# A change to a kernel

A Trainium2 kernel in raw Bass. Each change is traced through the code before it is run; then its result is given, and at the end why.

## The inputs

From the reference program:

~~~python
D_MODEL = 1024
BATCH = 1
SEQ = 1024
DEPTH = 1
D_HEAD = 64
H_SB = 8
H_DSA = 8
H_IDX = 8
D_IDX = 32
SB_W = H_SB * D_HEAD
DSA_W = H_DSA * D_HEAD
IDX_QW = H_IDX * D_IDX
IN_COLS = 3 * SB_W + 3 * DSA_W + IDX_QW + D_IDX + H_IDX + 2 * D_MODEL
D_FF = 4 * D_MODEL
N_META = 16
BLOCK_Q = 128
K_SEL_MAX = 256
ROPE_THETA = 500000.0
RMS_EPS = 1e-6
kernel_name = "hybrid_stickbreak_dsa_gated"
_drawn_inputs = setup_inputs
def setup_inputs(seed: int = 0) -> dict:
    key = jax.random.key(seed)
    ks = jax.random.split(key, 16)
    nrm = lambda k, shape, scale: jax.random.normal(k, shape, jnp.float32) * scale
    return {
        "x": nrm(ks[0], (BATCH, SEQ, D_MODEL), 1.0),
        "meta_tokens": nrm(ks[1], (N_META, D_MODEL), 1.0),
        "w_in": nrm(ks[2], (DEPTH, D_MODEL, IN_COLS), D_MODEL ** -0.5),
        "b_gate": nrm(ks[3], (DEPTH, 2 * D_MODEL), 0.1),
        "w_branch_sb": nrm(ks[4], (DEPTH, SB_W, D_MODEL), SB_W ** -0.5),
        "w_branch_dsa": nrm(ks[5], (DEPTH, DSA_W, D_MODEL), DSA_W ** -0.5),
        "w_out": nrm(ks[6], (DEPTH, D_MODEL, D_MODEL), D_MODEL ** -0.5),
        "g_mix_pre": 1.0 + nrm(ks[7], (DEPTH, D_MODEL), 0.02),
        "g_mix_post": 1.0 + nrm(ks[8], (DEPTH, D_MODEL), 0.02),
        "w_mlp_in": nrm(ks[9], (DEPTH, D_MODEL, D_FF), D_MODEL ** -0.5),
        "w_mlp_out": nrm(ks[10], (DEPTH, D_FF, D_MODEL), D_FF ** -0.5),
        "g_mlp_pre": 1.0 + nrm(ks[11], (DEPTH, D_MODEL), 0.02),
        "g_mlp_post": 1.0 + nrm(ks[12], (DEPTH, D_MODEL), 0.02),
    }
def setup_inputs(seed=0):
    import zlib
    import numpy as np
    out = dict(_drawn_inputs(seed))
    spreads = {}
    factors = {'g_mix_post': 30.502, 'g_mlp_pre': 38.498, 'g_mlp_post': 63.238}
    for name, (base, spread) in spreads.items():
        noise = np.random.default_rng([zlib.crc32(name.encode()), seed]).standard_normal(out[name].shape)
        drawn = base * np.exp(spread * noise) if base else spread * noise
        out[name] = __import__('jax').numpy.asarray(drawn.astype(out[name].dtype))
    for name, factor in factors.items():
        out[name] = (out[name] * factor).astype(out[name].dtype)
    return out
~~~

## The kernel

This version passes the check below. Parts that the changes do not touch are left out, as marked.

~~~python
import itertools
from contextlib import ExitStack
import numpy as np
import concourse.bass as bass
from concourse import mybir
F32, F32R, BF16, I32 = mybir.dt.float32, mybir.dt.float32r, mybir.dt.bfloat16, mybir.dt.int32
ALU, ACT = mybir.AluOpType, mybir.ActivationFunctionType
ds = bass.ds
P = 128
D = 1024
SEQ = 1024
META = 16
T = META + SEQ
KT = D // P
H, DH = 8, 64
HI, DI = 8, 32
# ... lines 17 to 22 left out
HALF = 512
# ... lines 24 to 33 left out
UNITS = [("iA", 0), ("iB", 0), ("iC", 0), ("rq", 0), ("rk", 0)]
# ... lines 35 to 41 left out
THIRDS = [(0, 348), (348, 696), (696, T)]
HALVES = [(META, META + HALF), (META + HALF, T)]
CHUNK = [(u, c0, c1) for u, (kind, p) in enumerate(UNITS) for c0, c1 in (HALVES if kind in ("iB", "rq", "q", "nq", "g") else THIRDS)]
NC_ALL = len(CHUNK)
FIRST_CHUNK = [min(n for n in range(NC_ALL) if CHUNK[n][0] == u) for u in range(U_BRANCH)]
LAST_CHUNK = [max(n for n in range(NC_ALL) if CHUNK[n][0] == u) for u in range(U_BRANCH)]
NC_STEP = FIRST_CHUNK[U_STEP]
ROPE_NO = {n: k for k, n in enumerate(n for n in range(NC_ALL) if UNITS[CHUNK[n][0]][0] in ROPED)}
LO_NO = {n: k for k, n in enumerate(n for n in range(NC_ALL) if UNITS[CHUNK[n][0]][0] not in ("v", "g"))}
CPU = {"iA": LAST_CHUNK[0] + 1}
STORES = []
for n_ in range(NC_ALL):
    kind_ = UNITS[CHUNK[n_][0]][0]
    dmas_ = {"iA": 8, "iC": 4, "v": 1, "g": 1}.get(kind_, 2)
    STORES.append(dmas_ + (STORES[n_ - 2] if n_ >= 2 else 0))
def even_chunks(keys):
    n = -(-keys // HALF)
# ... lines 59 to 69 left out
def pair_of(j):
    t, g, i = JOBS[j]
    return 4 * g + next(n for n, p in enumerate(PAIRS) if i in p)
# ... lines 73 to 76 left out
def pieces(g):
    h, cuts = 8 * g, []
    for n, (start, halves) in enumerate(((5, 2), (7, 1), (9, 2), (11, 1))):
# ... lines 80 to 100 left out
TPN, TP_BANK = {}, []
def tp_take(key, j):
    ring = (4, 5, 6) if j < NJ // 2 + 2 else (4, 5, 6, 0)
    TPN[key] = len(TP_BANK)
    TP_BANK.append(min(ring, key=lambda b: max([n for n, x in enumerate(TP_BANK) if x == b], default=-1)))
# ... lines 106 to 119 left out
SB_NO = {n_: k_ for k_, n_ in enumerate(SB_GROUPS)}
# ... lines 121 to 123 left out
TP_PREV = [max([m_ for m_ in range(n_) if TP_BANK[m_] == b_], default=None) for n_, b_ in enumerate(TP_BANK)]
# ... lines 125 to 137 left out
cost_ = lambda n: 3 * (CHUNK[n][2] - CHUNK[n][1]) * 0.4435
# ... lines 139 to 153 left out
STARTS = [[CHUNK[n_][0] for part_ in parts_ for n_, k_ in part_ if k_ == 0 and FIRST_CHUNK[CHUNK[n_][0]] == n_] for parts_ in FILL]
END_STEP = {CHUNK[n_][0]: j_ for j_ in range(NJ + 5) for part_ in ENDS[j_] for n_ in part_}
# ... lines 156 to 168 left out
USE = {job_: k_ for k_, job_ in enumerate(FIRST)}
def raw_no(j, odd):
    return 4 * (j // 2) + 2 * odd + j % 2
COPY_NO = {job_: k_ for k_, job_ in enumerate(x_ for x_ in FIRST if x_[0] in (1, 6, 5))}
ADD_NO = {job_: k_ for k_, job_ in enumerate(x_ for x_ in FIRST if x_[0] in (2, 7, 3))}
SQUARES = []
for k_, (p_, j_) in enumerate(FIRST):
# ... lines 176 to 179 left out
SQ_NO = {job_: k_ for k_, job_ in enumerate(SQUARES)}
# ... lines 181 to 193 left out
O_W = 16512
O_END = 229312
O_CONST = O_W + 6 * 4096
O_XA = O_CONST + 4608
# ... lines 198 to 211 left out
assert O_OST + 2048 <= O_END
def build(nc, x, meta, w_units, b_gate, g_pre, g_post, g_mlp_pre, g_mlp_post, ident, strict, fill,
          rope_i, rope_d, out):
    with ExitStack() as ctx:
        def at(name, shape, dt, off):
            return nc.alloc_sbuf_tensor_at(name, shape, dt, offset=off)
        def sem(name):
            return ctx.enter_context(nc.semaphore(name))
        def psum(stack, name, shape):
            return stack.enter_context(nc.psum_tensor(name, shape, F32))
        def scratch(name, *shape):
            return nc.dram_tensor(name, shape, F32, kind="Internal").ap()
        q_d, k_d = [scratch(f"q_d{t}", 2, H * DH, SEQ) for t in range(2)], [scratch(f"k_d{t}", 2, H * DH, T) for t in range(2)]
        v_d, iq_d, ik_d = scratch("v_d", 2 * H * DH, T), scratch("iq_d", 2, HI * DI, SEQ), scratch("ik_d", 2, DI, T)
        def head_rows(d, half, g):
            if g < H:
                return d[SB][half, g * DH:(g + 1) * DH, :]
            return d[DS][half].rearrange("(d h) t -> h d t", h=H)[g - H]
        g_d, o_d = scratch("g_d", 2 * D, SEQ), scratch("o_d", H, 2 * DH, SEQ)
        h1_d = nc.dram_tensor("h1_d", (SEQ, D), F32, kind="Internal").ap()
        w_raw = at("w_raw", [P, 2, KT, P], F32, O_W)
        w_hi = at("w_hi", [P, 2, KT, P], F32R, O_W + 8192)
        w_lo = at("w_lo", [P, 2, KT, P], F32R, O_W + 16384)
        idf = at("idf", [P, P], F32, O_CONST)
        idb = at("idb", [P, P], BF16, O_CONST + 512)
        strict_b = at("strict_b", [P, P], BF16, O_CONST + 768)
        fill_f = at("fill_f", [P, P], F32, O_CONST + 1024)
        strict_f = at("strict_f", [P, P], F32, O_CONST + 1536)
        bg = at("bg", [P, 2 * KT], F32, O_CONST + 2048)
        small = at("small", [P, 512], F32, O_CONST + 2560)
        x_hi = at("x_hi", [P, KT, T], F32R, O_XA)
        x_lo = at("x_lo", [P, KT, T], F32R, O_XA + KT * T * 4)
# ... lines 244 to 250 stand in the diff
        def round_unit(act, v, s, use):
            act.wait_ge(raw_landed[s], (use + 1) * 16)
            act.copy(w_hi[:, s], w_raw[:, s]).then_inc(hi_done, 1)
        def rest_unit(pool, v, s):
            pool.wait_ge(hi_done, v + 1)
            pool.tensor_tensor(w_lo[:, s], w_raw[:, s], w_hi[:, s].bitcast(F32), ALU.subtract).then_inc(lo_done, 1)
        def unit_mm(pe, s, a_hi, a_lo, outs, kts=range(KT), a_of=lambda kt: kt, before=None):
            kts = list(kts)
            for kt in kts:
                if before:
                    before(kt)
                for n, (w, a) in enumerate(((w_hi, a_hi), (w_hi, a_lo), (w_lo, a_hi))):
                    for o, c0, c1 in outs:
                        mm = pe.matmul(o, w[:, s, kt, :], a[:, a_of(kt), c0:c1], start=(kt == kts[0] and n == 0),
                                       stop=(kt == kts[-1] and n == 2))
            return mm
        xs = at("xs", [P, NT, D], F32, O_SEL)
        xn = at("xn", [P, 2, D], F32, O_SEL + NT * D * 4)
# ... lines 269 to 274 stand in the diff
            xn_done, t_done, h_done, l_done, cast_done = (sem("n_" + n) for n in ("xn", "t", "hi", "lo", "cast"))
            block = st.enter_context(nc.Block())
            def rows(c):
                return LAST if c == NT - 1 else P
            @block.sync
            def _(sp):
                def load_x(c):
                    if c == 0:
                        sp.dma_start(xs[0:META, 0], meta).then_inc(x_in[0], 16)
                        sp.dma_start(xs[META:P, 0], x[0:P - META, :]).then_inc(x_in[0], 16)
                    else:
                        sp.dma_start(xs[0:rows(c), c], x[c * P - META:c * P - META + rows(c), :]).then_inc(x_in[c], 16)
                load_x(0)
                sp.dma_start(g_bc[:], g_pre.broadcast_to([P, D])).then_inc(g_in, 16)
                load_x(1)
# ... lines 290 to 297 stand in the diff
            @block.scalar
            def _(act):
                act.activation(small[:, 30:31], nc.const_aps.tensor(1.0, (P, 1), F32), ACT.Sqrt)
                def first(c):
                    r, s = rows(c), c % 2
                    act.wait_ge(x_in[c], 32 if c == 0 else 16)
                    act.activation(junk1[0:r], xs[0:r, c], ACT.Square, accum_out=small[0:r, s:s + 1]).then_inc(sq_done, 1)
                    act.wait_ge(var_done, c + 1)
                    act.activation(small[0:r, 4 + s:5 + s], small[0:r, 2 + s:3 + s], ACT.Sqrt).then_inc(std_done, 1)
                def second(c):
                    r, s = rows(c), c % 2
                    act.wait_ge(t_done, c + 1)
                    act.copy(x_hi[:, :, c * P:c * P + r], tps[s][:, :, 0:r]).then_inc(h_done, 1)
                first(0)
# ... lines 312 to 319 stand in the diff
                dve.wait_ge(g_in, 16)
                def first(c):
                    r, s = rows(c), c % 2
                    dve.wait_ge(sq_done, c + 1)
                    dve.tensor_scalar(small[0:r, 2 + s:3 + s], small[0:r, s:s + 1], 1.0 / D, EPS, ALU.mult, ALU.add).then_inc(var_done, 1)
                    dve.wait_ge(std_done, c + 1)
                    dve.reciprocal(small[0:r, 6 + s:7 + s], small[0:r, 4 + s:5 + s]).then_inc(r_done, 1)
                    dve.wait_ge(r_done, c + 1)
                    dve.wait_ge(t_done, c - 1) if c >= 2 else None
                    dve.scalar_tensor_tensor(xn[0:r, s], xs[0:r, c], small[0:r, 6 + s:7 + s], g_bc[0:r], ALU.mult, ALU.mult).then_inc(xn_done, 1)
                def second(c):
                    r, s = rows(c), c % 2
                    cols = slice(c * P, c * P + r)
                    dve.wait_ge(h_done, c + 1)
                    dve.tensor_tensor(x_lo[:, :, cols], tps[s][:, :, 0:r], x_hi[:, :, cols].bitcast(F32), ALU.subtract).then_inc(l_done, 1)
                first(0)
                for c in range(1, NT):
                    first(c)
                    second(c - 1)
                second(NT - 1)
                dve.wait_ge(const_in, 48)
                dve.tensor_copy(strict_b[:], strict_f[:]).then_inc(cast_done, 1)
# ... lines 342 to 347 stand in the diff
                    pe.wait_ge(xn_done, c + 1)
                    if c >= 2:
                        pe.wait_ge(l_done, c - 1)
# ... lines 351 to 356 stand in the diff
                    rest_unit(pool, v, v)
        stage_hi = at("stage_hi", [P, 2, HALF], F32R, O_STAGE)
        stage_lo = at("stage_lo", [P, 2, HALF], F32R, O_STAGE + 4096)
        o_raw = [at(f"o_raw{s}", [P, SEQ], F32, O_STAGE + 4096 * s) for s in range(2)]
        q_st = [at(f"q_st{s}", [P, SEQ], F32R, O_QK + s * QK_SET) for s in range(2)]
        k_hi = [at(f"k_hi{s}", [P, T], F32R, O_QK + s * QK_SET + 4096) for s in range(2)]
        k_lo = [at(f"k_lo{s}", [P, T], F32R, O_QK + s * QK_SET + 4096 + 4 * T) for s in range(2)]
        v_raw = at("v_raw", [P, T // 2 + 8], F32, O_VRAW)
        v_hl = at("v_hl", [P, 2, NT, 2 * DH], F32R, O_V)
        a_buf = at("a_buf", [P, 3, T], F32, O_A)
        n_buf = at("n_buf", [P, 2, T + 1], F32, O_N)
        pt_hi = [at(f"pt_hi{n}", [P, (PT_A, PT_B)[n]], F32R, O_PT + 4 * PT_A * n) for n in range(2)]
        pt_lo = [at(f"pt_lo{n}", [P, (PT_A, PT_B)[n]], F32R, O_PT + 4 * (PT_A + PT_B) + 4 * PT_A * n) for n in range(2)]
        o_st = at("o_st", [P, 2, 2 * P], F32, O_OST)
        o_pair = [at(f"o_pair{p}", [P, SEQ], F32, O_XA + (KT + 4 + p) * SEQ * 4) for p in range(4)]
        r_wide = at("r_wide", [P, SEQ], F32, O_SEL)
        r_last = at("r_last", [P, SEQ], F32, O_STAGE + 4096)
        sc = at("sc", [P, STOT], F32, O_SC)
        sel_tmp = at("sel_tmp", [P, T], F32, O_SEL)
        o_hi = at("o_hi", [P, KT, SEQ], F32R, O_XA)
        o_lo = at("o_lo", [P, KT, SEQ], F32R, O_XA + KT * SEQ * 4)
        rp_cos = at("rp_cos", [P, T], F32, O_A)
        rp_sin = at("rp_sin", [P, T], F32, O_A + 4 * T)
        rp_t1 = at("rp_t1", [P, HALF], F32, O_A + 8 * T)
        rp_t2 = at("rp_t2", [P, HALF], F32, O_A + 8 * T + 2048)
        qi = [at(f"qi{h}", [P, SEQ], F32R, off) for h, off in enumerate(
            [O_N, O_N + 4096, O_V, O_V + 4096, O_PT + 4 * T + 8192] + [O_QK + QK_SET + 4096 * k for k in range(3)])]
        ki = at("ki", [P, T], F32R, O_PT)
        relu_b = at("relu_b", [P, 4, HALF], F32, O_PT + 4 * T)
        rp_swp = at("rp_swp", [P, HALF], F32, O_PT + 4 * T + 12288)
        w_t = at("w_t", [HI, SEQ], F32, O_SEL)
        w_tok = at("w_tok", [P, NB * HI], F32, O_PT + 4 * T + 14336)
        NS = NB - 1
        neg, sgn, thr_n = st_bits[:, 0:NS], st_bits[:, 7:14], st_bits[:, 14:21]
        cur, cand, cnt, keep = st_bits[:, 21:28], st_bits[:, 28:35], st_bits[:, 35:42], st_bits[:, 42:49]
        need, thr = st_bits[:, 50:57], st_bits[:, 57:64]
# ... lines 393 to 399 stand in the diff
            qi_in = [sem(f"f_qiin{h}") for h in range(HI)]
            s_ready, s_relu, s_acc, search_op = (sem("f_" + n) for n in ("sready", "srelu", "sacc", "search"))
            q_in, v_in = [sem("f_qin0"), sem("f_qin1")], sem("f_vin")
            n_one, z_tp = sem("f_none"), sem("f_ztp")
            z_ready, zs_used, zd_used = sem("f_z"), sem("f_zsused"), sem("f_zdused")
            scan_done, a_done, exp_done, recip = (sem("f_" + n) for n in ("scan", "a", "exp", "recip"))
            tp_ready, tp_hi, tp_free = sem("f_tp"), sem("f_tphi"), sem("f_tpfree")
            sb_hi, sb_lo = sem("f_sbhi"), sem("f_sblo")
            pv_done, o_free, r_spread = sem("f_pv"), sem("f_ofree"), sem("f_rspread")
            o_spilled = [sem("f_ospill0"), sem("f_ospill1")]
            or_in, or_sum, or_hi, or_lo = sem("f_orin"), sem("f_orsum"), sem("f_orhi"), sem("f_orlo")
            top_done = sem("f_top")
            op_hi, op_lo = sem("f_ophi"), sem("f_oplo")
            def pt_of(buf, j, tiles):
                k, i, m = pair_of(j), JOBS[j][2], len(tiles)
                if m == 1:
                    return buf[k % 2][:, pt_at(i, tiles[0][0]):pt_at(i, tiles[0][0]) + P].rearrange("p (c k) -> p c k", c=1)
                at0 = 2 * P * tiles[0][0]
                width = (PT_A, PT_B)[k % 2]
                whole = buf[k % 2][:, 0:width - P].rearrange("p (c b k) -> p c b k", b=2, k=P)
                assert at0 + 2 * P * m <= width - P and pt_at(i, tiles[-1][0]) < width - P
                return whole[:, tiles[0][0]:tiles[0][0] + m, i % 2, :]
            def o_part(k):
                return bk[7 if k < 4 * H or k % 2 == 0 else 1][:, 0:2 * P]
            def pair_cols(k):
                e, o = PAIRS[k % 4]
                return slice(e * P, (o + 1) * P)
            def sum_col(j):
                t, g, i = JOBS[j]
                return 128 + 16 * ((g - H) // 2) + 2 * i + g % 2
            block = st.enter_context(nc.Block())
            @block.sync
            def _(sp):
                def store(n):
                    u, c0, c1 = CHUNK[n]
# ... lines 435 to 440 left out
                    sp.wait_ge(hi_evac, n + 1)
                    for half, src in ((0, hi), (1, lo)):
                        if half == 1:
                            if kind in ("v", "g"):
                                break
                            sp.wait_ge(lo_evac, LO_NO[n] + 1)
# ... lines 447 to 540 left out
            def _(pool):
                def rest_chunk(n):
                    u = CHUNK[n][0]
                    if n in LO_NO:
                        b, w = n % 2, CHUNK[n][2] - CHUNK[n][1]
                        pool.wait_ge(hi_evac, n + 1)
                        pool.tensor_tensor(stage_lo[:, b, 0:w], stage_lo[:, b, 0:w].bitcast(F32), stage_hi[:, b, 0:w].bitcast(F32),
                                           ALU.subtract).then_inc(lo_evac, 1)
                    if n == LAST_CHUNK[u]:
                        rest_unit(pool, u + 2, u % 2)
                def rest_turned(j):
                    for k, tiles in enumerate(groups(JOBS[j][2])[:2]):
# ... lines 553 to 577 left out
            def _(pe):
                def bank_read(n):
                    kind = UNITS[CHUNK[n][0]][0]
                    if kind in ("v", "g") or n >= NC_STEP:
                        pe.wait_ge(hi_evac, n + 1)
                    elif kind in ROPED:
                        pe.wait_ge(rope_t1, ROPE_NO[n] + 1)
                    else:
                        pe.wait_ge(lo_evac, LO_NO[n] + 1)
                def project(n, kt):
                    u, c0, c1 = CHUNK[n]
                    b, s = n % 2, u % 2
                    if kt == 0:
                        if n == FIRST_CHUNK[u]:
                            pe.wait_ge(lo_done, u + 1)
                        if n >= 2:
                            bank_read(n - 2)
                    for k, (w, a) in enumerate(((w_hi, x_hi), (w_hi, x_lo), (w_lo, x_hi))):
                        mm = pe.matmul(pj[b][:, 0:c1 - c0], w[:, s, kt, :], a[:, kt, c0:c1], start=kt == 0 and k == 0,
                                       stop=kt == KT - 1 and k == 2)
                    if kt == KT - 1:
                        mm.then_inc(pj_done, 1)
                def index_score(m):
# ... lines 601 to 605 left out
                    pe.matmul(bk[2 + m % 4][:, 0:c1 - c0], qi[h][:, i * P:(i + 1) * P], ki[:, c0:c1], start=True,
# ... lines 607 to 614 left out
                def values(g):
                    pe.wait_ge(v_in, 32 * (g + 1))
                    for half in range(2):
# ... lines 618 to 620 left out
                        for m in range(5 - half):
                            at0 = META + (m - 1) * P if half == 0 else m * P
                            cols = slice(0, META) if (half, m) == (0, 0) else slice(at0, at0 + P)
                            mm = pe.transpose(bk[TP_BANK[n]][0:cols.stop - cols.start, m * DH:(m + 1) * DH], v_raw[row:row + DH, cols],
                                              idf[row:row + DH, row:row + DH])
                        mm.then_inc(tp_ready, 1)
                def scores(j):
# ... lines 628 to 632 left out
                    for m, (c0, c1) in enumerate(ZCH[i]):
# ... lines 634 to 638 left out
                        dst = bk[2 + z % 2][:, 0:c1 - c0]
                        masked = t == SB and c1 == keys
                        pe.matmul(dst, q, k_hi[s][:, c0:c1], start=True, stop=False)
                        mm = pe.matmul(dst, q, k_lo[s][:, c0:c1], start=False, stop=not masked)
                        if masked:
                            mm = pe.matmul(dst[:, c1 - c0 - P:c1 - c0], idb[:], strict_b[:], start=False, stop=True)
                        mm.then_inc(z_ready, 1)
                def turn(j):
# ... lines 647 to 651 left out
                    for k, tiles in enumerate(groups(i)):
                        n = TPN["p", j, k]
                        turn_bank(n)
                        for m, (slot, r, col) in enumerate(tiles):
                            mm = pe.transpose(bk[TP_BANK[n]][0:r, m * P:(m + 1) * P], a_buf[:, j % 3, col:col + r], idf[:])
                        mm.then_inc(tp_ready, 1)
                def turn_sums(p):
                    pe.wait_ge(r_spread, p + 1)
                    for half in range(2):
                        n = TPN["r", p, half]
                        turn_bank(n)
                        for m in range(4):
                            i = 4 * half + m
                            mm = pe.transpose(bk[TP_BANK[n]][:, m * P:(m + 1) * P], r_wide[:, i * P:(i + 1) * P], idf[:])
                        mm.then_inc(tp_ready, 1)
                def product(k, slots):
                    g, (e, o) = k // 4, PAIRS[k % 4]
                    hi, lo = pt_hi[k % 2], pt_lo[k % 2]
                    first, last = slots[0] == 0, slots[-1] == o + 1
                    if first and k == 4 * H + 1:
                        bank_read(NC_ALL - 2 + (1 + NC_ALL) % 2)
                    elif first and k:
                        pe.wait_ge(o_free, k if k <= 4 * H else k - 1)
                    for slot in slots:
                        for i in (e, o):
                            if slot % 4 == 0 and slot < i + 2:
                                n = TPN["p", 8 * g + BLOCKS.index(i), slot // 4]
                                if n in SB_NO:
                                    pe.wait_ge(sb_lo, SB_NO[n] + 1)
                                else:
                                    pe.wait_ge(tp_free, DVE_NO[n] + 1)
                        r = META if slot == 0 else P
                        if slot <= e + 1:
                            dst, cols = o_part(k), slice(2 * P * slot, 2 * P * slot + 2 * P)
                        else:
                            dst, cols = o_part(k)[:, P:2 * P], slice(pt_at(o, slot), pt_at(o, slot) + P)
                        for w in (hi, lo):
                            mm = pe.matmul(dst, v_hl[0:r, g % 2, slot, :], w[0:r, cols], start=slot == 0 and w is hi,
                                           stop=slot == o + 1 and w is lo)
                    if last:
# ... lines 692 to 698 stand in the diff
                                mm = pe.transpose(bk[7][:, i * HI:(i + 1) * HI], w_t[:, i * P:(i + 1) * P], idf[0:HI, 0:HI])
                            mm.then_inc(wt_t, 1)
                        for m in INDEX_AT[n][kt]:
                            if m == 0:
                                pe.wait_ge(ki_in, 64)
                            index_score(m)
                pe.wait_ge(s_relu, HI * NCH)
                pe.wait_ge(z_tp, 3)
                values(0)
                for j in range(NJ + 5):
                    if j < NJ:
                        scores(j)
                    for k, slots in PRODUCTS[j][0]:
                        product(k, slots)
                    for n, kt in FILL[j][0]:
                        project(n, kt)
                    if 2 <= j < NJ + 2:
                        turn(j - 2)
                    if j % NB == 4 and j // NB + 1 < 2 * H:
                        values(j // NB + 1)
                    if j in PAIR_AT:
                        turn_sums(PAIR_AT.index(j))
                    for n, kt in FILL[j][1]:
                        project(n, kt)
                    for k, slots in PRODUCTS[j][1]:
                        product(k, slots)
            def value_parts(g, half, n, part):
                d, m = slice(DH * part, DH * part + DH), 5 - half
                src = bk[TP_BANK[n]][:, 0:m * DH].rearrange("p (c d) -> p c d", c=m)
                return (slice(None), g % 2, slice(5 * half, 5 * half + m), d), src
            @block.scalar
            def _(act):
                def evacuate(n):
                    u, c0, c1 = CHUNK[n]
                    kind, p = UNITS[u]
                    b, w = n % 2, c1 - c0
                    act.wait_ge(pj_done, n + 1)
                    if kind in ROPED:
# ... lines 737 to 739 left out
                        act.copy(rp_swp[0:64, 0:w], pj[b][64:P, 0:w])
                        act.copy(rp_swp[64:P, 0:w], pj[b][0:64, 0:w]).then_inc(swapped, 1)
                    if n >= 2:
                        act.wait_ge(stored[b], 16 * STORES[n - 2])
                    if kind in ROPED:
                        act.wait_ge(rope_r, ROPE_NO[n] + 1)
                        act.copy(stage_hi[:, b, 0:w], rp_t1[:, 0:w]).then_inc(hi_evac, 1)
                    elif kind == "v":
                        act.copy(stage_hi[:, b, 0:w].bitcast(F32), pj[b][:, 0:w]).then_inc(hi_evac, 1)
                    elif kind == "g":
                        act.activation(stage_hi[:, b, 0:w].bitcast(F32), pj[b][:, 0:w], ACT.Sigmoid, bias=bg[:, p:p + 1]).then_inc(hi_evac, 1)
                    else:
                        if kind == "iC":
                            m0 = max(c0, META)
                            act.copy(w_t[:, m0 - META:c1 - META], pj[b][96:96 + HI, m0 - c0:w])
                        if u >= U_STEP:
                            act.copy(stage_lo[:, b, 0:w].bitcast(F32), pj[b][:, 0:w])
                        act.copy(stage_hi[:, b, 0:w], pj[b][:, 0:w]).then_inc(hi_evac, 1)
                    if n == LAST_CHUNK[u]:
                        round_unit(act, u + 2, u % 2, (u + 2) // 2)
                def relu(m):
# ... lines 761 to 764 left out
                    act.activation(relu_b[:, m % 4, 0:c1 - c0], bk[2 + m % 4][:, 0:c1 - c0], ACT.Relu).then_inc(s_relu, 1)
                def sticks(j):
                    t, g, i = JOBS[j]
                    keys = KEYS[i]
                    for m, (c0, c1) in enumerate(ZCH[i]):
                        z = Z_END[j] - len(ZCH[i]) + m
                        src = bk[2 + z % 2][:, 0:c1 - c0]
# ... lines 772 to 789 left out
                def round_weights(j):
                    t, g, i = JOBS[j]
                    for k, tiles in enumerate(groups(i)):
# ... lines 793 to 796 left out
                        src = bk[TP_BANK[n]][:, 0:m * P].rearrange("p (c k) -> p c k", c=m)
# ... lines 798 to 833 left out
                for n in range(NC_STEP):
                    for kt in range(KT):
                        for m in INDEX_AT[n][kt]:
# ... lines 837 to 865 left out
            def _(dve):
                def rotate(n):
                    u, c0, c1 = CHUNK[n]
# ... lines 869 to 874 left out
                    if r:
                        dve.wait_ge(lo_evac, LO_NO[n])
                    dve.tensor_tensor(rp_t1[:, 0:w], pj[b][:, 0:w], rp_cos[:, c0:c1], ALU.mult).then_inc(rope_t1, 1)
# ... lines 878 to 881 left out
                def rest(n):
                    u, c0, c1 = CHUNK[n]
# ... lines 884 to 887 left out
                    if kind in ROPED:
                        rotate(n)
                        dve.wait_ge(hi_evac, n + 1)
                        dve.tensor_tensor(stage_lo[:, b, 0:w], rp_t1[:, 0:w], stage_hi[:, b, 0:w].bitcast(F32), ALU.subtract).then_inc(lo_evac, 1)
                    else:
                        dve.wait_ge(hi_evac, n + 1)
                        dve.tensor_tensor(stage_lo[:, b, 0:w], pj[b][:, 0:w], stage_hi[:, b, 0:w].bitcast(F32), ALU.subtract).then_inc(lo_evac, 1)
# ... lines 895 to 904 left out
                def select():
# ... lines 906 to 920 left out
                    for j, b in enumerate(range(1, NB)):
# ... lines 922 to 928 left out
                    for j, b in enumerate(range(1, NB)):
# ... lines 930 to 933 left out
                    for j, b in enumerate(range(1, NB)):
# ... lines 935 to 937 left out
                    for bit in reversed(range(BITS)):
# ... lines 939 to 941 left out
                        for j, b in enumerate(range(1, NB)):
# ... lines 943 to 953 left out
                    for j, b in enumerate(range(1, NB)):
# ... lines 955 to 957 left out
                    for j, b in enumerate(range(1, NB)):
# ... lines 959 to 965 left out
                    for j, b in enumerate(range(1, NB)):
# ... lines 967 to 1002 left out
                def logits(j):
# ... lines 1004 to 1010 left out
                    for m, (c0, c1) in enumerate(ZCH[i]):
# ... lines 1012 to 1017 left out
                        dve.tensor_tensor_reduce(n_buf[:, s, c0:c1], bk[2 + z % 2][:, 0:c1 - c0], mask,
# ... lines 1019 to 1023 left out
                def scale_pair(p):
# ... lines 1025 to 1028 left out
                    for half in range(2):
                        n = TPN["r", p, half]
                        src, cols = bk[TP_BANK[n]][:], slice(half * HALF, (half + 1) * HALF)
# ... lines 1032 to 1036 left out
                def rest_weights(j):
                    t, g, i = JOBS[j]
                    for k, tiles in enumerate(groups(i)):
# ... lines 1040 to 1043 left out
                        dve.tensor_tensor(pt_of(pt_lo, j, tiles), bk[TP_BANK[n]][:, 0:m * P].rearrange("p (c k) -> p c k", c=m), pt_of(pt_hi, j, tiles).bitcast(F32),
# ... lines 1045 to 1056 left out
                for n in range(NC_STEP):
                    for kt in range(KT):
                        if n == W_AT and kt == 0:
                            dve.wait_ge(wt_t, 1)
                            dve.tensor_copy(w_tok[:], bk[7][:, 0:NB * HI]).then_inc(wt_done, 1)
                            dve.wait_ge(wt_done, 1)
                        for m in INDEX_AT[n][kt]:
# ... lines 1064 to 1066 left out
                for q in range(3):
                    dve.memset(bk[4 + q][:], 0.0).then_inc(z_tp, 1)
                for q in range(2):
                    dve.memset(n_buf[:, q, T:T + 1], 1.0).then_inc(n_one, 1)
                dve.wait_ge(n_one, 2)
                rest_values(0)
                search, spent, due = select(), 0.0, 0.0
                for j in range(NJ + 6):
                    if 1 <= j < NJ + 1 and JOBS[j - 1][0] == SB:
                        stick(j - 1)
                    if j > NJ // 2 and j % 16 == 0:
                        reciprocals((j - NJ // 2) // 16 - 1)
                    if j < NJ and JOBS[j][0] == DS:
                        logits(j)
                    if j < NJ + 5:
                        for n in ENDS[j][0]:
                            rest(n)
                    due += SEARCH[j][0]
                    while spent < due:
                        spent += next(search, 1e9)
                    if 2 <= j < NJ + 2:
                        rest_weights(j - 2)
                    for k in (OUT_AT[j - 1] if j else ()):
                        if k >= 4 * H:
                            add_bottom(k)
                    if j % NB == 4 and j // NB + 1 < 2 * H:
                        rest_values(j // NB + 1)
                    if j in PAIR_AT:
                        scale_pair(PAIR_AT.index(j))
                    if j < NJ + 5:
                        for n in ENDS[j][1]:
                            rest(n)
                    due += SEARCH[j][1]
                    while spent < due:
                        spent += next(search, 1e9)
        gate = at("gate", [P, 2, 2, SEQ], F32, O_BACK)
        gated = at("gated", [P, 2, 2, SEQ], F32, O_BACK + 16384)
        m_hi = at("m_hi", [P, KT, SEQ], F32R, O_RB)
        m_lo = at("m_lo", [P, KT, SEQ], F32R, O_RB + KT * SEQ * 4)
        O_TOP = O_RB + 2 * KT * SEQ * 4
        f_d = scratch("f_d", FF // 2, 7, P, HALF)
        raw3 = at("raw3", [P, D], F32, O_TOP)
        raw_ring = [raw3[:]] + [w_raw[:, s].rearrange("p k n -> p (k n)") for s in (U_OUT % 2, (U_OUT + 1) % 2)]
        ring_in = [sem(f"t_raw{r}") for r in range(3)]
        V0 = U_OUT + 2
        def load_ring(sp, v):
            sp.wait_ge(lo_done, v - 2)
            r = (v - V0) % 3
            sp.dma_start(raw_ring[r], w_units[v * P:(v + 1) * P, :]).then_inc(ring_in[r], 16)
        def wide(name, off):
            return at(name, [P, D], F32R, off)
        row_hi = [w_hi[:, (U_OUT + k) % 2].rearrange("p k n -> p (k n)") for k in range(2)]
        row_lo = [w_lo[:, (U_OUT + k) % 2].rearrange("p k n -> p (k n)") for k in range(2)]
        row_hi += [wide(f"row_hi{k}", O_XA + (k - 2) * 8192)[:] for k in range(2, KT)]
        row_lo += [wide(f"row_lo{k}", O_XA + (k - 2) * 8192 + 4096)[:] for k in range(2, KT)]
        O_SLOTS, O_MH, O_ML = O_XA + 49152, O_RB, O_RB + KT * SEQ * 4
        HT = KT // 2
        gb = at("gb", [P, 2, D], F32, O_SEL)
        rr, nn = at("rr", [P, 2, D], F32, O_BACK), at("nn", [P, 2, D], F32, O_BACK + 8192)
        t2_raw, t3_raw = (at(n, [P, HT, HALF], F32, O_BACK + 16384 + 8192 * i) for i, n in enumerate(("t2_raw", "t3_raw")))
        m_raw = at("m_raw", [P, KT, SEQ], F32, O_ML)
        t_hi = [at(f"t_hi{i}", [P, HT, HALF], F32R, O_XA + 16384 * i) for i in range(3)]
        t_lo = [at(f"t_lo{i}", [P, HT, HALF], F32R, O_XA + 16384 * i + 8192) for i in range(3)]
        junk_m = at("junk_m", [P, D], F32, O_SLOTS + 12288)
        slot_at = [O_SLOTS, O_SLOTS + 4096, O_SLOTS + 8192, O_W + 8192, O_W + 12288, O_SLOTS + 12288]
        s_hi = [at(f"s_hi{r}", [P, HT, P], F32R, o) for r, o in enumerate(slot_at)]
        s_lo = [at(f"s_lo{r}", [P, HT, P], F32R, o + 2048) for r, o in enumerate(slot_at)]
        unit_at = [O_W, O_W + 4096, O_TOP, O_TOP + 4096, O_BACK + 4096, O_BACK + 8192]
        u_raw = [at(f"u_raw{r}", [P, KT, P], F32, o) for r, o in enumerate(unit_at)]
        s13 = [at(f"s13_{x}", [P, HT, P], F32, O_W + 20480 + 2048 * x) for x in range(2)]
        s24 = [at(f"s24_{x}", [P, HT, P], F32, O_SEL + 4096 + 2048 * x) for x in range(2)]
        def pair_of_tiles(name, off):
            return [at(f"{name}{x}", [P, HALF], F32, off + 2048 * x) for x in range(2)]
# ... lines 1140 to 1143 left out
        QP = 4
        f_raw = [at(f"f_raw{r}", [P, QP, HALF], F32, O_ML + 16384 * r) for r in range(2)]
        f_hi = [at(f"f_hi{r}", [P, QP, HALF], F32R, O_XA + 16384 * r) for r in range(2)]
        f_lo = [at(f"f_lo{r}", [P, QP, HALF], F32R, O_XA + 16384 * r + 8192) for r in range(2)]
        v_hi = [at(f"v_hi{r}", [P, QP, HALF], F32R, O_MH + 16384 * r) for r in range(2)]
        v_lo = [at(f"v_lo{r}", [P, QP, HALF], F32R, O_MH + 16384 * r + 8192) for r in range(2)]
        b_raw = {n: at(f"b{n}", [P, QP, HALF], F32, o) for n, o in ((11, O_ML + 8192), (12, O_W), (22, O_TOP), (21, O_BACK + 16384))}
        t13 = at("t13", [P, QP, HALF], F32, O_ML + 24576)
        t24 = at("t24", [P, QP, HALF], F32, O_SEL)
# ... lines 1153 to 1157 left out
        with ExitStack() as st:
            bank = [psum(st, f"bank{i}", [P, 2 * HALF]) for i in range(4)]
            half_bank = [bank[i // 2][:, i % 2 * HALF:(i % 2 + 1) * HALF] for i in range(8)]
            g_in5 = [sem("b_g0"), sem("b_g1")]
            br_done, br_free, add_done, mh_done, ml_done = (sem("b_" + n) for n in ("mm", "free", "add", "mh", "ml"))
# ... lines 1163 to 1182 left out
            block = st.enter_context(nc.Block())
            stat = lambda q, t: small[:, 32 + 8 * q + t:33 + 8 * q + t]
            TSUM_NO = {(p, c): 4 * c + n for c in range(FF // 8) for n, p in enumerate((5, 6, 7, 4))}
# ... lines 1186 to 1204 left out
            def _(sp):
# ... lines 1206 to 1222 left out
                sp.wait_ge(lo_done, U_MLP)
# ... lines 1224 to 1247 left out
                def load_b(n, c):
                    row = (U_MLP + FF + 8 * c) * P
                    part = w_units[row:row + 8 * P, :].rearrange("(q two p) n -> two p q n", two=2, p=P)[n // 10 - 1]
                    sp.dma_start(b_raw[n][:], part[:, :, (n % 10 - 1) * HALF:(n % 10) * HALF]).then_inc(b_in[n], 16)
# ... lines 1252 to 1338 left out
                for t in range(4, NB):
                    parts = ((0, D),) if t < NB - 1 else ((0, HALF), (HALF, D))
# ... lines 1341 to 1346 left out
            def _(pool):
# ... lines 1348 to 1352 left out
                for v in range(V0, U_MLP):
                    pool.wait_ge(hi_done, v + 1)
                    pool.tensor_tensor(row_lo[v - U_OUT], raw_ring[(v - V0) % 3], row_hi[v - U_OUT].bitcast(F32), ALU.subtract).then_inc(lo_done, 1)
# ... lines 1356 to 1379 left out
            def _(pe):
                for k in range(KT):
                    u = U_BRANCH + k
                    pe.wait_ge(lo_done, u + 1)
                    if k >= 2:
                        pe.wait_ge(br_free, k - 1)
                    for t in range(2):
                        outs = [(bank[2 * (k % 2) + t][:, c * HALF:(c + 1) * HALF], c * HALF, (c + 1) * HALF) for c in range(2)]
                        mm = unit_mm(pe, u % 2, o_hi, o_lo, outs, kts=range(4 * t, 4 * t + 4),
                                     before=lambda kt: pe.wait_ge(last_out, 2) if k == 0 and kt == KT - 1 else None)
                    mm.then_inc(br_done, 1)
                def row_pass(ps, a_hi, a_lo, k, cols, first, last):
                    for n, (a, w) in enumerate(((a_hi, row_hi[k]), (a_lo, row_hi[k]), (a_hi, row_lo[k]))):
                        for c in range(2):
                            mm = pe.matmul(ps[:, c * HALF:(c + 1) * HALF], a[:, cols], w[:, c * HALF:(c + 1) * HALF],
                                           start=first and n == 0, stop=last and n == 2)
                    return mm
                def mix_tile(t, ks):
                    for k in ks:
                        if t == 0:
                            pe.wait_ge(lo_done, U_OUT + k + 1)
                            pe.wait_ge(ml_done, k + 1)
                        mm = row_pass(mix_ps[t], m_hi[:, k], m_lo[:, k], k, slice(t * P, (t + 1) * P), k == 0, k == KT - 1)
                    if k == KT - 1:
                        mm.then_inc(mix_done, 1)
                def turn(t):
# ... lines 1406 to 1408 left out
                    for j in range(KT):
                        mm = pe.transpose(turn_ps[:, j, :], nn[:, t % 2, j * P:(j + 1) * P], idf[:])
                    mm.then_inc(turned, 1)
                def operand(p):
                    one, two = slice(0, HALF), slice(HALF, SEQ)
# ... lines 1414 to 1419 left out
                def inner(k):
# ... lines 1421 to 1458 left out
                    for n, (b_hi, b_lo) in enumerate(operand(p)):
                        for i, (w, b) in enumerate(((s_hi, b_hi), (s_hi, b_lo), (s_lo, b_hi))):
                            mm = pe.matmul(dst, w[r][:, n, :], b, start=p in (1, 2, 5) and n == 0 and i == 0,
                                           stop=n == HT - 1 and i == 2, skip_group_check=True)
                    mm.then_inc(product, 1)
                def outer(i):
                    p, c = SECOND[i]
                    r = i % 2
                    for t in range(QP):
# ... lines 1468 to 1476 left out
                        for q in range(QP):
# ... lines 1478 to 1480 left out
                            for n, (a, w) in enumerate(((f_hi, v_hi), (f_lo, v_hi), (f_hi, v_lo))):
                                mm = pe.matmul(dst, a[r][:, q, t * P:(t + 1) * P], w[r][:, q, :],
                                               start=p in (1, 5, 2) and q == 0 and n == 0,
                                               stop=q == QP - 1 and n == 2, skip_group_check=True)
                        mm.then_inc(tile_done, 1)
# ... lines 1486 to 1506 left out
            def _(act):
                def round_ring(v):
                    r, use = (v - V0) % 3, (v - V0) // 3
                    act.wait_ge(ring_in[r], use * 16 + 16)
                    act.copy(row_hi[v - U_OUT], raw_ring[r]).then_inc(hi_done, 1)
# ... lines 1512 to 1523 left out
                def round_second(i, h):
# ... lines 1525 to 1535 left out
                    act.copy(f_hi[i % 2][:, halves(h)], f_raw[i % 2][:, halves(h)]).then_inc(fh, 1)
                act.wait_ge(last_out, 1)
                act.copy(o_hi[:, KT - 1, :], o_pair[3][:]).then_inc(last_hi, 1)
                for k in range(KT):
                    u = U_BRANCH + k
                    act.wait_ge(br_done, k + 1)
                    round_unit(act, u + 2, u % 2, (u + 2) // 2)
# ... lines 1543 to 1663 left out
                for t in range(4, NB):
                    act.wait_ge(acc_done, 4 * (N2 - 2) + t - 3)
                    act.wait_ge(sq_sum, 2 * NB + t)
                    act.activation(junk[:, HALF:D], acc[:, t, HALF:D], ACT.Square, accum_out=stat(12, t)).then_inc(sq_sum, 1)
                for t in range(4, NB):
                    act.wait_ge(acc_done, 4 * (N2 - 1) + t - 3)
                    act.wait_ge(sq_sum, 2 * NB + t + 4)
                    act.activation(junk[:, 0:HALF], acc[:, t, 0:HALF], ACT.Square, accum_out=stat(8, t)).then_inc(sq_sum, 1)
                    last_root(t)
            @block.vector
            def _(dve):
# ... lines 1675 to 1818 left out
                def rest_second(i, h):
# ... lines 1820 to 1824 left out
                    dve.tensor_tensor(f_lo[r][:, halves(h)], f_raw[r][:, halves(h)], f_hi[r][:, halves(h)].bitcast(F32), ALU.subtract).then_inc(fl, 1)
# ... lines 1826 to 1875 left out
                def outer_add(i, t):
                    p, c = SECOND[i]
                    a, b = TO_HALF[p]
                    dst = acc[:, 4 * a + t, b * HALF:(b + 1) * HALF]
# ... lines 1880 to 1897 left out
                def right_gain(t):
                    dve.tensor_tensor(scaled[t][:, HALF:D], acc[:, t, HALF:D], g_fin[:, HALF:D], ALU.mult).then_inc(scaled_done, 1)
                    dve.wait_ge(sq_sum, 2 * NB + t + 1)
                    dve.tensor_scalar(stat(13, t), stat(12, t), 1.0 / D, EPS, ALU.mult, ALU.add).then_inc(var_done, 1)
                def left_gain(t):
                    dve.wait_ge(acc_done, 4 * (N2 - 1) + t - 3)
                    dve.tensor_tensor(scaled[t][:, 0:HALF], acc[:, t, 0:HALF], g_fin[:, 0:HALF], ALU.mult).then_inc(scaled_done, 1)
                def final_row(t):
# ... lines 1906 to 1911 left out
                    for c0, c1 in ((0, D),) if t < NB - 1 else ((0, HALF), (HALF, D)):
# ... lines 1913 to 1939 left out
    def unit(rows, c0, w=P):
# ... lines 1941 to 1990 left out
~~~

## The check

Each version is built for the chip and then run in the instruction-level simulator with its race detector on. The run must end, and the outputs must be finite and agree with the reference within bounds. A version can fail by a data race, a semaphore race, a deadlock, NaN or inf, wrong values, a read of memory that it has not written, or a refusal by the build. The simulator fills memory that was never written with NaN and refuses most reads of bytes that still belong to an earlier tile.

## Change 1, to the kernel above

~~~diff
--- before.py
+++ after.py
@@ -244,7 +244,7 @@
         counted = at("counted", [P, STOT], mybir.dt.uint8, O_SEL)
         mask0, st_bits = small[:, 256:256 + KEYS[0]], small[:, 400:464]
         raw_landed = [sem("raw_landed0"), sem("raw_landed1")]
-        hi_done, lo_done = sem("hi_done"), sem("lo_done")
+        hi_done, lo_done, pj_done = sem("hi_done"), sem("lo_done"), sem("f_pj")
         def load_unit(sp, v, s):
             sp.wait_ge(lo_done, v - 1)
             sp.dma_start(w_raw[:, s], w_units[ds(v * P, P), :].rearrange("p (k n) -> p k n", k=KT)).then_inc(raw_landed[s], 16)
@@ -269,6 +269,7 @@
         g_bc = at("g_bc", [P, D], F32, O_SEL + NT * D * 4 + 8192)
         junk1 = at("junk1", [P, D], F32, O_SEL + NT * D * 4 + 12288)
         with ExitStack() as st:
+            first_ps = [psum(st, f"n_first{i}", [P, HALF]) for i in range(2)]
             tps = [psum(st, f"n_tps{i}", [P, KT, P]) for i in range(2)]
             const_in, id_in, g_in, sq_done, var_done, std_done, r_done = (sem("n_" + n) for n in ("const", "id", "g", "sq", "var", "std", "r"))
             x_in = [sem(f"n_x{c}") for c in range(NT)]
@@ -290,8 +291,8 @@
                 sp.dma_start(idf[:], ident).then_inc(id_in, 16)
                 for c in range(2, NT):
                     load_x(c)
-                    if c in (3, 5):
-                        v = (c - 3) // 2
+                    if c in (2, 5):
+                        v = (c - 2) // 3
                         sp.dma_start(w_raw[:, v], w_units[v * P:(v + 1) * P, :].rearrange("p (k n) -> p k n", k=KT)).then_inc(raw_landed[v], 16)
                 for t, src in ((fill_f, fill), (strict_f, strict), (bg, b_gate)):
                     sp.dma_start(t[:], src).then_inc(const_in, 16)
@@ -312,8 +313,8 @@
                 for c in range(1, NT):
                     first(c)
                     second(c - 1)
-                    if c in (5, 7):
-                        round_unit(act, (c - 5) // 2, (c - 5) // 2, 0)
+                    if c in (4, 7):
+                        round_unit(act, (c - 4) // 3, (c - 4) // 3, 0)
                 second(NT - 1)
             @block.vector
             def _(dve):
@@ -342,6 +343,17 @@
                 dve.tensor_copy(idb[:], idf[:]).then_inc(cast_done, 1)
             @block.tensor
             def _(pe):
+                def first_chunk(n, kts):
+                    u, c0, c1 = CHUNK[n]
+                    if kts[0] == 0:
+                        pe.wait_ge(lo_done, u + 1)
+                        pe.wait_ge(l_done, -(-c1 // P))
+                    for kt in kts:
+                        for k, (w, a) in enumerate(((w_hi, x_hi), (w_hi, x_lo), (w_lo, x_hi))):
+                            mm = pe.matmul(first_ps[n][:, 0:c1 - c0], w[:, u, kt, :], a[:, kt, c0:c1], start=kt == 0 and k == 0,
+                                           stop=kt == KT - 1 and k == 2)
+                    if kts[-1] == KT - 1:
+                        mm.then_inc(pj_done, 1)
                 pe.wait_ge(id_in, 16)
                 for c in range(NT):
                     r, s = rows(c), c % 2
@@ -351,6 +363,8 @@
                     for kt in range(KT):
                         mm = pe.transpose(tps[s][:, kt, 0:r], xn[0:r, s, kt * P:(kt + 1) * P], idf[0:r, 0:r])
                     mm.then_inc(t_done, 1)
+                    if c >= 5:
+                        first_chunk((c - 5) // 2, range(4 * ((c - 5) % 2), 4 * ((c - 5) % 2) + 4))
             @block.gpsimd
             def _(pool):
                 for v in range(2):
@@ -393,7 +407,7 @@
         with ExitStack() as st:
             bk = [psum(st, f"bk{i}", [P, HALF]) for i in range(8)]
             pj = bk[0:2]
-            pj_done, hi_evac, lo_evac = sem("f_pj"), sem("f_hi"), sem("f_lo")
+            hi_evac, lo_evac = sem("f_hi"), sem("f_lo")
             stored = [sem("f_stored0"), sem("f_stored1")]
             tab_in, swapped, rope_t1, rope_t2, rope_r = (sem("f_" + n) for n in ("tab", "swapped", "t1", "t2", "r"))
             ki_in, wt_t, wt_done = sem("f_kiin"), sem("f_wtt"), sem("f_wtok")
@@ -692,7 +706,8 @@
                         mm.then_inc(pv_done, 1)
                 for n in range(NC_STEP):
                     for kt in range(KT):
-                        project(n, kt)
+                        if n >= 2:
+                            project(n, kt)
                         if n == W_AT and kt == 0:
                             pe.wait_ge(hi_evac, LAST_CHUNK[2] + 1)
                             for i in range(NB):
~~~

### Trace

1. Hunks in order.
 - `pj_done` ("f_pj") is created beside `hi_done, lo_done`.
 - `first_ps`, two `[P, HALF]` PSUM tensors, comes before `tps` in the first stack.
 - SP weight loads move from c in (3, 5) to c in (2, 5), with `v = (c - 2) // 3`.
 - ACT rounding moves from c in (5, 7) to c in (4, 7), slot `(c - 4) // 3`.
 - PE gains `first_chunk`, called after the transposes for c >= 5.
 - The second stack no longer creates `pj_done`.
 - PE skips `project(n, kt)` for n < 2.

2. PSUM space. `first_ps[i]` is 512*4 = 2048 bytes, one bank. `tps[i]` is 8*128*4 = 4096 bytes, two banks. The total is 2 + 4 = 6 of 8 banks, so it fits. Each `first_ps` group holds 348 columns, within one bank of 512 fp32.

3. Do `pj[0]` and `pj[1]` name the bytes that `first_ps` wrote? `first_ps` is taken first in an otherwise empty stack (no other psum call before it is printed), so banks 0 and 1. The stack closes, then `bk` takes eight one-bank tensors in order, filling all of PSUM, and `pj = bk[0:2]`. With in-order allocation, bk0 and bk1 are banks 0 and 1. This read is under a different name from the write. The bytes are physically written, and this is raw PSUM addressing without tile slots. The allocator's order is not printed as code, so some risk stays on this point.

4. Weight load values. c = 2 gives v = 0, c = 5 gives v = 1. Each fires `raw_landed[v]` +16. ACT at c = 4 calls `round_unit(act, 0, 0, 0)`, waiting `raw_landed[0] >= 16`; at c = 7 `round_unit(act, 1, 1, 0)` waits `raw_landed[1] >= 16`. Each semaphore has one DMA in flight, so 16 means all landed. The Trainium skill's DMA page says only the full 16 shows landed data, and that is what is waited for. `hi_done` still runs 1, 2, and Pool's `rest_unit(pool, v, v)` waits v + 1.

5. `first_chunk` trips. NT is 9 (1040 = 8*128 + 16). c = 5: n = 0, kts 0..3. c = 6: n = 0, kts 4..7. c = 7: n = 1, kts 0..3. c = 8: n = 1, kts 4..7. `UNITS[0]` is "iA", not in the HALVES list, so chunk 0 is (0, 348), chunk 1 is (348, 696), both u = 0. `w[:, u, kt, :]` reads slot 0, the slot unit 0 was rounded into. `project` would use s = u % 2 = 0, b = n % 2 = n: the same slot and banks.

6. Are the operands written in time? At c = 5, `lo_done >= 1` means Pool wrote `w_lo[:, 0]`, itself after `hi_done >= 1`. `l_done >= 3` (ceil 348/128) covers tiles 0..2, columns 0..383. For n = 1, ceil(696/128) = 6, so tiles 0..5, columns 0..767. Each `l_done` follows DVE's wait on `h_done >= c + 1`, so `x_hi` is covered too. The halves at c = 6 and 8 add no waits; their tiles are those already waited for.

7. Could PE block in a cycle? At c = 5 PE has issued transposes 0..5. `lo_done >= 1` needs ACT past `first(4)`, `second(3)`; `second(3)` needs `t_done >= 4`, already issued. `first(4)` needs DVE's `var_done` 5, and DVE `first(4)` waits only for `t_done >= 3` beyond statistics. At c = 7, `l_done >= 6` is DVE `second(5)`, after DVE `first(6)`, which waits `t_done >= 5`; `second(5)` needs `h_done` 6, from `t_done` 6. PE has issued 0..7. DVE `first(7)` wants `t_done >= 6`, also issued. At c = 6 transposing tile 6 needs `l_done >= 5`, which comes from tile 4. The chain always points to earlier PE work, so it advances.

8. Does the transpose between the two halves disturb the open group? Chunk 0 starts at c = 5 (`start=kt == 0 and k == 0`) and stops at c = 6. Tile 6's transposes go into `tps`. The PSUM page of the Trainium skill says a first matmul clears written-bits over its own bank and quadrants only; `tps` lies in other banks, so the sum in `first_ps[0]` keeps accumulating. ACT and DVE reads of `tps` touch other banks than PE's `first_ps` writes, so no collision arises.

9. SBUF concurrency: while PE reads `x_hi[:, kt, 0:348]`, ACT may write `x_hi[:, :, 640:]`. The columns are disjoint per kt, though strided ranges interleave. The passing kernel already lets ACT `second(8)` write `x_hi` beside DVE's read of tile 7, the same interleaving, with bytes disjoint. For chunk 1 (348..695), the later writes are tiles 6..8 from column 768. `round_unit` at c = 7 writes `w_hi[:, 1]`, not slot 0.

10. `pj_done` counts. Chunk 0's last matmul gives 1, chunk 1's gives 2, then `project(2, ...)` gives 3. ACT `evacuate(n)` waits `pj_done >= n + 1`. One engine increments in order, and the TensorE page says matmuls complete in program order, so no value is ambiguous. No second creation of "f_pj" remains.

11. Removed `project(0)` and `project(1)`: the wait that leaves is `lo_done >= 1`, moved into `first_chunk`; `bank_read` was not used for n < 2. Chunk 2 is in unit 0 and had no `lo_done` wait of its own; PE has already met it. Chunk 2 reads columns 696..1039, needing tiles up to 8: the wait in `first_chunk` covers only 6. Could that be early? The first block closes before the second opens. Chunk 2's `bank_read(0)` also waits for `rope_t1`, raised by DVE's multiply of chunk 0, which itself waits for `swapped` from ACT's copies, issued after ACT's own `second(8)`. `project(2)` writes bank 0 only after chunk 0 was read from it; `project(3)` waits on chunk 1.

12. Weight reuse: `round_unit(act, 2, 0, 1)` overwrites `w_hi[:, 0]` after `evacuate(2)`, that is `pj_done >= 3`, beyond both early chunks. `load_unit` for v = 2 waits `lo_done >= 1`, after Pool's read of `w_raw[:, 0]`. `INDEX_AT` is still walked for n < 2, so index scores are not dropped; its contents are not printed.

13. `tps` moved to banks 2..5. Later writes there, such as `index_score` and the memsets of `bk[4 + q]`, belong to the second block, beyond the same block boundary that formerly separated `tps` from bank 0.

14. Operand legality: `w_hi`, `x_hi` are F32R as in `project`, widths are 348, outputs are fp32 PSUM. The arithmetic order per chunk is unchanged, so values should be identical.

15. No fault was found. The riskiest access is ACT's read of `pj[0]` written as `first_ps[0]`; it is closed by placing `first_ps` ahead of `tps`, plus `act.wait_ge(pj_done, n + 1)`. The forecast is a pass, with doubt left for the allocation order and cross-name reading.

Verdict before the run: it passes the check (chance of passing: 88 in 100).

### Result

The version read memory that it had not written, or went out of bounds.

~~~text
RuntimeError: Attempt to read data for psum tensor bk0 (id: 5) accessed memory that's potentially conflicting with
  - n_first0 (line 221, 
~~~

## Trying a fix

The message, cut after "line 221, ", says that a read through `bk0` met bytes still held by `n_first0`. `first_chunk` writes chunk 0 through `first_ps[0]`, named `n_first0`; the first stack then closes, and `bk` creates `bk0` over the same bank. With `project` skipped for n < 2, nothing writes `bk0` before `evacuate(0)` or the vector engine reads `pj[0]`. Step 3 placed the bytes rightly but took the change of name as harmless. Chunk 1 has the same slip through `n_first1` and `bk1`. The fault is the `first_ps` line in a stack that closes too early. A repair can use one pair of tensors living across both blocks. `ctx` would hold them too long: the four two-bank tensors of `bank` later need all eight banks.

~~~diff
--- before.py
+++ after.py
@@ -269,6 +269,7 @@
         g_bc = at("g_bc", [P, D], F32, O_SEL + NT * D * 4 + 8192)
         junk1 = at("junk1", [P, D], F32, O_SEL + NT * D * 4 + 12288)
+        pj_stack = ExitStack()
+        pj = [psum(pj_stack, f"bk{i}", [P, HALF]) for i in range(2)]
         with ExitStack() as st:
-            first_ps = [psum(st, f"n_first{i}", [P, HALF]) for i in range(2)]
             tps = [psum(st, f"n_tps{i}", [P, KT, P]) for i in range(2)]
             const_in, id_in, g_in, sq_done, var_done, std_done, r_done = (sem("n_" + n) for n in ("const", "id", "g", "sq", "var", "std", "r"))
@@ -351,5 +352,5 @@
                     for kt in kts:
                         for k, (w, a) in enumerate(((w_hi, x_hi), (w_hi, x_lo), (w_lo, x_hi))):
-                            mm = pe.matmul(first_ps[n][:, 0:c1 - c0], w[:, u, kt, :], a[:, kt, c0:c1], start=kt == 0 and k == 0,
+                            mm = pe.matmul(pj[n][:, 0:c1 - c0], w[:, u, kt, :], a[:, kt, c0:c1], start=kt == 0 and k == 0,
                                            stop=kt == KT - 1 and k == 2)
                     if kts[-1] == KT - 1:
@@ -406,6 +407,6 @@
         need, thr = st_bits[:, 50:57], st_bits[:, 57:64]
         with ExitStack() as st:
-            bk = [psum(st, f"bk{i}", [P, HALF]) for i in range(8)]
-            pj = bk[0:2]
+            st.enter_context(pj_stack)
+            bk = pj + [psum(st, f"bk{i}", [P, HALF]) for i in range(2, 8)]
             hi_evac, lo_evac = sem("f_hi"), sem("f_lo")
             stored = [sem("f_stored0"), sem("f_stored1")]
~~~

Both early chunks are now written and read through the same `bk0` and `bk1`. The first block uses 2 + 4 banks, the second 2 + 6, and `st` closes `pj_stack` last, so all eight banks are free for `bank`. `tps` may now share banks with other `bk` tensors than before, but the printed uses write those before reading. What remains is a fault in the left-out readers of `pj` that the refused read hid; a pass is likely. Chance of passing: 88 in 100.

The patched version passed the check.

The run confirms that writing and reading through one pair of tensors satisfies the check; no chip ran the patched version. The early chunks, their matmuls and waits stay, and no overlap is given up. By the printed lines the same instructions likely reach the same banks, so the patch meets the ownership rule and quiets the check rather than changing what the program does. `pj[1]` was mended with `pj[0]`, and no run tested it alone. The fault that the try feared in the left-out readers of `pj` did not show in this run.

## Why change 1 failed

The check's text states the rule: most reads of bytes that still belong to an earlier tile are refused. Before the change, `project` wrote chunks 0 and 1 through the tensors that their readers use.

The PSUM page of the Trainium skill says that accumulate bits belong to physical PSUM, and `act.wait_ge(pj_done, n + 1)` orders the evacuation. A chip would therefore likely read the right sums; the failing version was not run on one.

The trace in hindsight. Step 3 asked about the right pair, then closed it wrongly: "The bytes are physically written, and this is raw PSUM addressing without tile slots." It assumed that ownership by an earlier tensor matters only for pool tiles, against the check's own text. The remaining doubt went to the allocation order, which held for bank 0, as the message's overlap confirms.

Step 15 repeated the error, naming this very access as riskiest and closing it with the stack order and the `pj_done` wait. Neither gives the reader's tensor a write of its own.

The counts in steps 2, 4, 6, 7 and 10 stand. Step 9 gave one bound wrongly: at c = 5 the waits that PE has passed do not cover ACT's `second(4)`, so ACT may write `x_hi` from column 512, not only from 640. Columns 0 to 347 are still disjoint from it, so the conclusion holds.

To carry over. When a change moves a producer into an earlier allocation scope, check that the later reader uses the same tensor, kept open over both blocks, or that the reader's own tensor is written before it is read; matching addresses and a correct semaphore do not satisfy this simulator's ownership check.
